# A change to a kernel

A Trainium2 kernel in Tile. Each change is traced through the code before it is run; then its result is given, and at the end why.

## The inputs

From the reference program:

~~~python
D_MODEL = 1024
BATCH = 1
SEQ = 512
DEPTH = 2
PLE_DIM = 256
GRID_W = 64
EPS = 1e-6
ROPE_THETA = 10000.0
HA = 4
DH_A = 64
DV_A = 2 * DH_A
WIDTH_A = HA * DV_A
QBLK = 128
CB = 512
CONV_W = 31
HC = 8
DC = 64
WIDTH_C = HC * DC
NA_KR = 8
NA_KC = 16
D_FF = int(math.ceil(8 * D_MODEL / 3 / 256) * 256)
COLS = [
    HA * 2 * DH_A,
    HA * 2 * DH_A,
    WIDTH_A,
    2 * CB,
    WIDTH_C,
    WIDTH_C,
    WIDTH_C,
    3 * D_MODEL,
]
SPLITS = list(np.cumsum(COLS)[:-1].tolist())
D_IN = int(sum(COLS))
kernel_name = "hybrid_diffattn_conformer_natten_block"
_drawn_inputs = setup_inputs
def setup_inputs(seed: int = 0) -> dict:
    key = jax.random.key(seed)
    ks = iter(jax.random.split(key, 32))
    L, D = DEPTH, D_MODEL
    def nrm(shape, scale):
        return jax.random.normal(next(ks), shape, jnp.float32) * scale
    def gain(shape):
        return 1.0 + nrm(shape, 0.02)
    return {
        "x": nrm((BATCH, SEQ, D), 1.0),
        "p": nrm((DEPTH, BATCH, SEQ, PLE_DIM), 1.0),
        "norm_mix": gain((L, D)),
        "w_in": nrm((L, D, D_IN), D ** -0.5),
        "lam_q1": nrm((L, DH_A), 0.1),
        "lam_k1": nrm((L, DH_A), 0.1),
        "lam_q2": nrm((L, DH_A), 0.1),
        "lam_k2": nrm((L, DH_A), 0.1),
        "subln_g": gain((L, DV_A)),
        "conv_w": nrm((L, CONV_W, 1, CB), CONV_W ** -0.5),
        "conv_b": nrm((L, CB), 0.02),
        "cln_g": gain((L, CB)),
        "cln_b": nrm((L, CB), 0.02),
        "rpb": nrm((L, HC, 2 * NA_KR - 1, 2 * NA_KC - 1), 0.02),
        "w_br_a": nrm((L, WIDTH_A, D), WIDTH_A ** -0.5),
        "w_br_b": nrm((L, CB, D), CB ** -0.5),
        "w_br_c": nrm((L, WIDTH_C, D), WIDTH_C ** -0.5),
        "w_o": nrm((L, D, D), D ** -0.5),
        "norm_ffn": gain((L, D)),
        "w_ffn_gate": nrm((L, D, D_FF), D ** -0.5),
        "w_ffn_up": nrm((L, D, D_FF), D ** -0.5),
        "w_ffn_down": nrm((L, D_FF, D), D_FF ** -0.5),
        "norm_ple": gain((L, D)),
        "w_ple_in": nrm((L, PLE_DIM, D), PLE_DIM ** -0.5),
        "w_ple_gate": nrm((L, D, D), D ** -0.5),
        "norm_final": gain((D,)),
    }
def setup_inputs(seed=0):
    import zlib
    import numpy as np
    out = dict(_drawn_inputs(seed))
    spreads = {}
    factors = {'norm_mix': 2.743,
     'subln_g': 5.781,
     'conv_b': 3.297,
     'cln_g': 5.805,
     'cln_b': 6.187,
     'rpb': 8.0,
     'norm_ffn': 3.454,
     'norm_ple': 8.0,
     'norm_final': 2.804}
    for name, (base, spread) in spreads.items():
        noise = np.random.default_rng([zlib.crc32(name.encode()), seed]).standard_normal(out[name].shape)
        drawn = base * np.exp(spread * noise) if base else spread * noise
        out[name] = __import__('jax').numpy.asarray(drawn.astype(out[name].dtype))
    for name, factor in factors.items():
        out[name] = (out[name] * factor).astype(out[name].dtype)
    return out
~~~

## The kernel

This version passes the check below. Parts that the changes do not touch are left out, as marked.

~~~python
import math
import numpy as np
import concourse.bass as bass
import concourse.bacc as bacc
import concourse.tile as tile
from concourse import mybir
from concourse.bass_utils import run_bass_kernel_spmd
from concourse.masks import make_identity
F32 = mybir.dt.float32
F32R = mybir.dt.float32r
I32 = mybir.dt.int32
AF = mybir.ActivationFunctionType
ALU = mybir.AluOpType
AX = mybir.AxisListType
PSUM = bass.MemoryType.PSUM
DRAM = bass.MemoryType.DRAM
P = 128
L = 2
S = 512
GW = 64
GR = 8
D = 1024
KD = 8
HA = 4
HC = 8
CB = 512
CONV_W = 31
HALO = CONV_W // 2
NA_KR = 8
NA_KC = 16
NW = 256
KEY0 = (0, 64, 192, 256)
PLE = 256
DFF = 2816
NFB = DFF // P
HB = NFB // 2
EPS = 1e-6
OFF_QA, OFF_KA, OFF_VA, OFF_GLU = 0, 512, 1024, 1536
OFF_QC, OFF_KC, OFF_VC, OFF_G = 2560, 3072, 3584, 4096
FILL = -1.0e30
PAR_L = 8 + 8 + 8 + 1 + 4 + 4 + 4 + 4 * CONV_W
PAR = L * PAR_L + 8
WARM = 10
BG = dict(glu=2, natten=3, diff=1, gatec=2, branchc=1, gateb=5, mergea=4, mergea2=2)
FIRST = (["v"] * 4 + ["pt"] * 2 + ["y", "b"], ["y"] * 5 + ["pt"] * 2 + ["b"])
EARLY = 6
GAP = 144
BACC = dict(dynamic_dma_scratch_size=1024)
def lam_init(i):
    return 0.8 - 0.6 * math.exp(-0.3 * i)
class Net:
    def __init__(self, nc, tc, a):
        self.nc, self.tc, self.a = nc, tc, a
        self.uid = 0
        self.phase = "pre"
        self.act_set = None
        self.act_now = []
        self.act_prev = []
        self.live = []
# ... lines 60 to 63 left out
        self.chunks = 0
        self.col = self.rb = self.xin = None
    def run(self, gen):
        e = [self.now, gen, self.phase]
        self.live.append(e)
        self.step(e)
        return e
    def step(self, e):
        ph, self.phase = self.phase, e[2]
        try:
            e[0] = self.now + next(e[1])
            e[2] = self.phase
        except StopIteration:
            self.live.remove(e)
        self.phase = ph
    def tick(self):
        self.now += 1
        for e in list(self.live):
            while e in self.live and e[0] <= self.now:
                self.step(e)
        if self.queue and max(self.free, self.queue[0][0]) <= self.now:
            _, gen, ph, gap = self.queue.pop(0)
            self.free = self.now + gap
            old, self.phase = self.phase, ph
            self.run(gen)
            self.phase = old
    def later(self, gen, delay, gap):
        self.queue.append((self.now + delay, gen, self.phase, gap))
    def drain(self, e):
        while e in self.live:
            self.step(e)
    def chunk(self):
        self.chunks += 1
        if self.chunks % 4 == 0:
            self.tick()
    def ready(self, fn):
        if self.rb is not None:
            fn()
        else:
            self.wait.append((self.phase, fn))
    def nm(self, s):
        self.uid += 1
        return f"{self.phase}_{s}_{self.uid}"
    def sb(self, tag, shape, dt=F32, bufs=None):
        return self.pool.tile(shape, dt, name=self.nm(tag), tag=tag, bufs=bufs or self.bufs[tag])
    def parts_of(self, tag, shape, n, dt=F32):
        t = self.sb(tag, [P, n, *shape], dt)
        return [t[:, k] for k in range(n)]
    def ps(self, tag, shape=(P, 512), dt=F32):
        return self.psum.tile(list(shape), dt, name=self.nm(tag), tag=tag, bufs=self.pbufs[tag])
    def act(self, out, in_, func, table=None, **kw):
        i = self.nc.scalar.activation(out, in_, func, **kw)
        if table is not None:
            if table != self.act_set:
                self.act_prev, self.act_now, self.act_set = self.act_now, [], table
            for q in self.act_prev:
                self.tc.add_manual_dep(
                    i.ins, q,
                    mybir.DependencyInfo(mybir.DependencyClass.NoSync, mybir.DependencyReason.DATA),
                    reason="table",
                )
            self.act_now.append(i.ins.name)
        return i
    def tt(self, out, a, b, op):
        return self.nc.vector.tensor_tensor(out, a, b, op)
    def stt(self, out, a, s, b, op0, op1):
        return self.nc.vector.scalar_tensor_tensor(out, a, s, b, op0, op1)
    def split(self, hi, lo, src):
        self.act(hi, src, AF.Copy)
        self.tt(lo, src, hi.bitcast(F32), ALU.subtract)
    def weights(self, ap, n):
        with self.tc.high_priority(offset=min(self.w_ahead, self.tc.cur_priority - self.p0)):
            raw = self.sb("wr", [P, 1024])
            hi = self.sb("wh", [P, 1024], F32R)
            lo = self.sb("wl", [P, 1024], F32R)
            self.nc.sync.dma_start(raw[:, :n], ap[:, :n])
            self.split(hi[:, :n], lo[:, :n], raw[:, :n])
        return hi, lo
    def mm3(self, out, wh, wl, ah, al, first, last):
        mm = self.nc.tensor.matmul
        mm(out, wh, ah, start=first, stop=False)
        mm(out, wh, al, start=False, stop=False)
        mm(out, wl, ah, start=False, stop=last)
    def gemm(self, out, ap, acts, first=True, last=True):
        n = len(acts)
        for o in range(0, n, 8):
            c = min(8, n - o)
            wh, wl = self.weights(ap[:, o * P:(o + c) * P], c * P)
            for k in range(c):
                s = slice(k * P, (k + 1) * P)
                h = self.halves(acts[o + k])
                self.mm3(out, wh[:, s], wl[:, s], h[0], h[1],
                         first and o + k == 0, last and o + k == n - 1)
                self.chunk()
    def pair(self, outs, aps, acts):
        ws = [self.weights(ap, 1024) for ap in aps]
        n = len(acts)
        for ks in (range(n - 1), (n - 1,)):
            for out, (wh, wl) in zip(outs, ws):
                for k in ks:
                    s = slice(k * P, (k + 1) * P)
                    self.mm3(out, wh[:, s], wl[:, s], *self.halves(acts[k]), k == 0, k == n - 1)
                    self.chunk()
    def norm(self, sq, n, waits, done, spread=True, eps=None):
        nc = self.nc
        yield waits[0]
        st = self.ps("tr", (P, 4, P))
        for c in range(4):
            nc.tensor.transpose(st[:, c, :], sq[:, c * P:(c + 1) * P], self.ident)
        sm = self.sb("sm", [P, 4])
        nc.vector.tensor_reduce(out=sm, in_=st, op=ALU.add, axis=AX.X)
        ms = self.sb("sm", [P, 4])
        if eps is None:
            nc.vector.tensor_scalar(ms, sm, 1.0 / n, EPS, ALU.mult, ALU.add)
        else:
            self.stt(ms, sm, 1.0 / n, eps, ALU.mult, ALU.add)
        col = self.sb("rc", [P, 4])
        nc.gpsimd.tensor_tensor(col, ms, self.power, ALU.pow)
        yield waits[1]
        bc = self.ps("tr", (P, 4, P))
        for c in range(4):
            nc.tensor.transpose(bc[:, c, :], col[:, c:c + 1].to_broadcast([P, P]), self.ident)
        bc = bc.rearrange("p a b -> p (a b)")
        done(col, self.spread(bc) if spread else bc)
    def rows(self, col, rb):
        self.col, self.rb = col, rb
        wait, self.wait = self.wait, []
        for ph, fn in wait:
            old, self.phase = self.phase, ph
            fn()
            self.phase = old
        if self.xin:
            self.renorm = self.run(self.scaled(self.xin))
            self.xin = None
    def scaled(self, xs):
        for k, x in enumerate(xs):
            yield 1
            self.tt(x, x, self.rb, ALU.mult)
            self.hs.append(self.operand(x, self.par(self.i, "mix", k), "h"))
    def main_norm(self, sq, waits=(2, 2), x=None):
        self.col = self.rb = None
        self.xin, self.hs = x, []
        self.run(self.norm(sq, D, waits, self.rows))
    def spread(self, bc):
        r = self.sb("r", [P, 512])
        self.act(r, bc, AF.Copy)
        return r
    def operand(self, x, g, h):
        if h == "b":
            h = self.sb(h, [P, 512], F32R), self.sb(h, [P, 512], F32R)
        elif isinstance(h, str):
            h = self.sb(h, [P, 2, 512], F32R)
        hi, lo = self.halves(h)
        self.act(hi, x, AF.Copy, scale=g)
        self.stt(lo, x, g, hi.bitcast(F32), ALU.mult, ALU.subtract)
        return h
    def halves(self, h):
        return h if isinstance(h, tuple) else (h[:, 0, :], h[:, 1, :])
    def norm_chunk(self, k, x, g, tag, st):
        if k == KD - 1:
            self.sumsq(k, x, st)
        h = self.operand(x, g, tag)
        if k < KD - 1:
            self.sumsq(k, x, st)
        return h
    def sumsq(self, k, x, st):
        if k == 0:
            st.append(self.sb("ss", [P, 512]))
            self.act(st[0], x, AF.Square)
        else:
            q = self.sb("t", [P, 512])
            self.act(q, x, AF.Square)
            self.tt(st[0], st[0], q, ALU.add)
    def build(self):
        nc, tc, a = self.nc, self.tc, self.a
        self.bufs = dict(wr=3, wh=3, wl=3, h=8, qk=2, kh=2, v=4, pt=2, y=5, z=5, x=4, t=7, rp=4,
                         e=4, a=3, r=3, ss=1, sm=8, rc=4, b=2, s=8)
        self.bg, self.w_ahead = BG, 400
        self.pbufs = dict(mm=3, sc=2, tr=2, av=1)
        with tc.tile_pool(name="sb", bufs=1) as self.pool, \
                tc.tile_pool(name="ps", bufs=1, space=PSUM) as self.psum, \
                tc.tile_pool(name="dr", bufs=1, space=DRAM) as dram:
            xs = dram.tile([KD, P, 512], F32, name="xs")
            self.pis = dram.tile([KD, P, 512], F32, name="pis")
            with tc.manual_schedule(engines={mybir.EngineType.PE}):
                h = self.opening()
                xsrc = a["xT"]
                for i in range(L):
                    h = self.layer(i, h, xsrc, xs)
                    xsrc = xs
    def opening(self):
        nc, a = self.nc, self.a
        self.parts = self.sb("par", [P, PAR], bufs=1)
        self.small()
        mix = slice(0, KD)
        xc = [t for _ in range(KD // 2) for t in self.parts_of("x", [512], 2)]
        nc.sync.dma_start(xc[0], a["xT"][0])
        nc.scalar.dma_start(self.parts[:, mix], a["par"][:, mix])
        self.consts()
        warm = self.ps("av")
        for _ in range(WARM):
            nc.tensor.matmul(warm, self.zero_r, self.zero_r[:, None, :].to_broadcast([P, 4, P]),
                             start=True, stop=True)
        blocks = []
        lows = [t for _ in range(2) for t in self.parts_of("qk", [1024], 2, F32R)]
        raws = {"t": [self.sb("t", [P, P]) for _ in range(4)],
                "rp": [self.sb("rp", [P, 384]) for _ in range(4)],
                "e": [self.sb("e", [P, 512]) for _ in range(4)]}
        for m in range(4):
            src = a["w_in"][0, (OFF_GLU + (0 if m % 2 else CB)) // P + m // 2]
            blocks.append((src, self.sb("y", [P, 1024], F32R), lows[m],
                           self.ps("sc" if m == 3 else "mm")))
        self.first = [b[3] for b in blocks]
        h, st = [], []
        self.i, self.phase = 0, "glu"
        for k in range(KD):
            if k > 1:
                nc.sync.dma_start(xc[k], a["xT"][k])
            pieces = {0: (0, P, "t"), 1: (P, 512, "rp"), 4: (512, 1024, "e")}
            if k == 0:
                nc.scalar.dma_start(raws["t"][0], blocks[0][0][:, 0:P])
                nc.scalar.dma_start(xc[1], a["xT"][1])
                nc.scalar.dma_start(self.parts[:, KD:], a["par"][:, KD:])
            h.append(self.operand(xc[k], self.par(0, "mix", k), FIRST[0][k]))
            if k in pieces:
                c0, c1, tag = pieces[k]
                for m, (src, wh, wl, _) in enumerate(blocks):
                    raw = raws[tag][m]
                    if k or m:
                        nc.sync.dma_start(raw, src[:, c0:c1])
                    self.split(wh[:, c0:c1], wl[:, c0:c1], raw)
            s = slice(k * P, k * P + P)
# ... lines 296 to 303 left out
        self.p0 = self.tc.cur_priority
        return h
    def small(self):
        for tag in ("ident", "ones"):
            self.sb(tag, [P, P], bufs=1)
        for tag in ("onesr", "zeror"):
            self.sb(tag, [P, P], F32R, bufs=1)
        for tag, n in (("b", 2 * NW), ("s", 10), ("sm", 8), ("rc", 4)):
            self.sb(tag, [P, n])
        for tag, n in (("lam", 2 * L), ("nlam", L), ("subg", L), ("power", 4)):
            self.sb(tag, [P, n], bufs=1)
        self.sb("gap", [P, GAP], bufs=1)
    def par(self, i, name, k=0):
        off = {"mix": 0, "ffn": 8, "ple": 16, "sub": 24, "cb": 25, "lg": 29, "lb": 33, "cw": 37}
        c = L * PAR_L + k if name == "fin" else i * PAR_L + off[name] + k
        return self.parts[:, c:c + 1]
# ... lines 320 to 341 left out
        self.act(ls, ls, AF.Exp, table="exp")
# ... lines 343 to 350 left out
    def layer(self, i, h, xsrc, xs):
# ... lines 352 to 374 left out
        self.diff_in(3, sd, ya)
        for m in range(1, KD):
            self.gate_c(acc, m)
        for m in range(2):
            self.gate_b(gb, m, AF.Copy, None)
        for g in acc + gb:
            self.act(g, g, AF.Sigmoid, table="sigmoid")
        self.branch_c(acc, yc)
        for m in range(2, 4):
            self.gate_b(gb, m, AF.Sigmoid, "sigmoid")
        self.merge_a(ya, acc)
        conv = self.run(self.conv(cs, yb))
        pairs = self.inputs()
        for m in range(4, KD):
            self.gate_b(gb, m, AF.Sigmoid, "sigmoid")
            for n in ((0, 1), (2,), (3, 4), (5,))[m - 4]:
                self.input_block(pairs, n)
        self.drain(conv)
        mg = self.merge_b(yb, acc, gb)
        x, h = self.w_o(mg, xsrc)
        h = self.ffn(h, x)
        return self.ple(h, x, xs, self.inputs())
    def proj(self, col0, tag="mm"):
        if self.first:
            return self.first.pop(0)
        ps = self.ps(tag)
        self.gemm(ps, self.a["w_in"][self.i, col0 // P], self.h)
        return ps
    def glu(self, zs):
        self.phase = "glu"
        if not self.first:
            self.first = [self.ps("mm") for _ in range(2)]
            self.pair(self.first, [self.a["w_in"][self.i, (OFF_GLU + o) // P] for o in (CB, 0)], self.h)
        nc = self.nc
        for j in range(4):
            sg, ta = self.sb("t", [P, 512]), self.sb("t", [P, 512])
            z = self.sb("z", [P, GW + 2 * HALO, GR])
            zs.append(z)
            pg = self.proj(OFF_GLU + CB + j * P, "sc" if self.i == 0 and j == 2 else "mm")
            def gate(pg=pg, sg=sg):
                self.tt(sg, pg, self.rb, ALU.mult)
                self.act(sg, sg, AF.Sigmoid, table="sigmoid")
            self.ready(gate)
            pa = self.proj(OFF_GLU + j * P)
            def value(j=j, pa=pa, sg=sg, ta=ta, z=z):
# ... lines 420 to 442 left out
    def background(self, after, n):
        ph, self.phase = self.phase, "conv"
        for _ in range(n):
            i = next(self.todo, None)
            if i is not None:
                self.tc.add_manual_dep(
                    i.ins, after.ins.name,
                    mybir.DependencyInfo(mybir.DependencyClass.NoSync, mybir.DependencyReason.DATA),
                    reason="background")
        self.phase = ph
    def conv(self, cs, ys):
        self.phase = "conv"
        nc, i = self.nc, self.i
        for _ in self.todo:
# ... lines 457 to 462 left out
        mu = self.ps("tr")
        nc.tensor.matmul(mu, self.ones, sm, start=True, stop=True)
        st = []
        for j, c in enumerate(cs):
            self.stt(c, mu, -1.0 / CB, c, ALU.mult, ALU.add)
            self.sumsq(j, c, st)
        def done(col, rb):
            for j, c in enumerate(cs):
                self.tt(c, c, rb, ALU.mult)
                sg = self.sb("t", [P, 512])
                self.act(sg, c, AF.Sigmoid, table="sigmoid",
                         scale=self.par(i, "lg", j), bias=self.par(i, "lb", j))
                self.nc.vector.tensor_scalar(c, c, self.par(i, "lg", j), self.par(i, "lb", j),
                                             ALU.mult, ALU.add)
                if j % 2 == 0:
                    two = self.parts_of("qk", [2, 512], 2, F32R)
                y = two[j % 2]
                self.tt(c, c, sg, ALU.mult)
                self.split(y[:, 0, :], y[:, 1, :], c)
                ys.append(y)
        yield from self.norm(st[0], CB, (3, 1), done)
    def values(self, ap, parts):
        mm = self.nc.tensor.matmul
        accs = [self.ps("mm", (P, 2, 256)) for _ in range(2)]
# ... lines 487 to 509 left out
    def natten_in(self, pr, st, ys):
        self.phase = "natten"
        st4 = self.sb("qk", [P, 4, 512], F32R)
# ... lines 513 to 516 left out
            nat, low = self.sb("kh", [P, 512], F32R), self.sb("t", [P, 512], F32R)
# ... lines 518 to 527 left out
        for n in range(4):
            self.later(self.natten_unit(pr, n // 2, n % 2, st4, k2, st, box, ys[pr]), 5, 1)
    def stack(self, nat, low, one, two):
        for n, part in enumerate((nat, low)):
            for st, r in ((one, 64 * n), (two, 64 - 64 * n)):
                for u in range(2):
                    if st is not None:
                        self.nc.sync.dma_start(st[r:r + 64, u].bitcast(F32),
                                               part[64 * u:64 * u + 64].bitcast(F32))
    def natten_v(self, g, st):
        self.phase = "natten"
        def parts(v, a):
            v = v.rearrange("p (u a b c) -> p u a b c", u=2, b=2, c=64)
            a = a.rearrange("p (u a c) -> p u a c", u=2, c=64)
            return [(v[:, u, :, u], v[:, u, :, 1 - u], a[:, u]) for u in range(2)]
# ... lines 543 to 547 left out
        st["v", g] = vs, vd
    def natten_unit(self, pr, half, u, st4, k2, st, box, y):
        nc, i = self.nc, self.i
        mm = nc.tensor.matmul
        head = 2 * pr + u
        b = self.sb("b", [P, 2, NW])
        with self.tc.high_priority(offset=100):
# ... lines 555 to 559 left out
            sc = self.ps("sc", (P, NW))
# ... lines 561 to 575 left out
        for t, (_, own) in enumerate(es):
            self.act(own, own, AF.Copy, scale=m[:, 4 + t:5 + t])
        yield 2
        pt = self.ps("tr", (P, 2, 256))
        pt2 = self.ps("tr", (P, P))
        p2 = self.sb("a", [P, P], F32R)
        for t, (e, _) in enumerate(es):
# ... lines 583 to 593 left out
        pp = self.sb("pt", [P, 2, 2, 256], F32R)
# ... lines 595 to 600 left out
            box[half] = self.ps("av", (P, 2, 256))
        av = box[half][:, u]
# ... lines 603 to 612 left out
    def gate_c(self, acc, m):
        self.phase = "gatec"
        ps = self.proj(OFF_G + 2 * D + m * P)
        if m % 2 == 0:
            acc += self.parts_of("x", [512], 2)
        self.background(self.act(acc[m], ps, AF.Copy), self.bg["gatec"])
    def branch_c(self, acc, ys):
        self.phase = "branchc"
        for m in range(KD):
            ps = self.ps("mm")
            self.gemm(ps, self.a["w_br_c"][self.i, m], ys)
            self.background(self.tt(acc[m], acc[m], ps, ALU.mult), self.bg["branchc"])
    def merge_a(self, ys, acc):
        self.phase = "mergea"
        for m in range(KD):
            ps = self.proj(OFF_G + m * P)
            g = self.sb("t", [P, 512])
            self.background(self.act(g, ps, AF.Sigmoid, table="sigmoid"), self.bg["mergea"])
            pb = self.ps("mm")
            self.gemm(pb, self.a["w_br_a"][self.i, m], ys)
            self.tt(g, g, pb, ALU.mult)
            self.background(self.tt(acc[m], acc[m], g, ALU.add), self.bg["mergea2"])
    def gate_b(self, gs, m, func, table):
        self.phase = "gateb"
        ps = self.proj(OFF_G + D + m * P)
        if m % 2 == 0:
            gs += self.parts_of("v", [512], 2)
        self.background(self.act(gs[m], ps, func, table=table), self.bg["gateb"])
    def merge_b(self, ys, acc, gs):
        self.phase = "mergeb"
        out = []
        for m in range(KD):
            pb = self.ps("mm")
            self.gemm(pb, self.a["w_br_b"][self.i, m], ys)
            self.tt(gs[m], gs[m], pb, ALU.mult)
            self.tt(acc[m], acc[m], gs[m], ALU.add)
            mg = self.sb("y" if m < 5 else "v", [P, 2, 512], F32R)
            self.split(mg[:, 0, :], mg[:, 1, :], acc[m])
            out.append(mg)
        return out
    def scores(self, out, st4, k2, u, qs, ks):
        for n, st in enumerate((st4[:, 2 + u], k2[:, u])):
            self.nc.tensor.matmul(out, st4[:, u, qs], st[:, ks], start=n == 0, stop=n == 1)
    def diff_in(self, head, st, ys):
        self.phase = "diff"
        if head == 0:
            st["tabs"] = []
            for t in range(2):
                c = self.sb("r", [P, 512])
                self.nc.sync.dma_start(c, self.a["rope"][t])
                st["tabs"].append(c)
        st4 = self.sb("qk", [P, 4, 512], F32R)
        k2 = self.sb("x", [P, 2, 512], F32R)
        for s, off in enumerate((OFF_QA, OFF_KA)):
            ps = self.proj(off + head * P)
            raw, rot = self.sb("rp", [P, 512]), self.sb("rp", [P, 512])
            self.act(raw, ps, AF.Copy, scale=1.0 if s else 0.125)
            for b in range(4):
                o = b ^ 1
                self.nc.sync.dma_start(rot[32 * b:32 * b + 32], raw[32 * o:32 * o + 32])
            self.background(self.tt(raw, raw, st["tabs"][0], ALU.mult), self.bg["diff"])
            self.tt(rot, rot, st["tabs"][1], ALU.mult)
            self.tt(raw, raw, rot, ALU.add)
            nat, low = self.sb("kh", [P, 512], F32R), raw.bitcast(F32R)
            self.split(nat, low, raw)
            self.stack(nat, low, st4[:, 2 * s:2 * s + 2], k2 if s else None)
        box = dict(s0=self.sb("sm", [P, 4]))
        for qt in range(4):
            self.later(self.diff_unit(head, qt, st4, k2, st, box, ys), 6 if head else 7, 2)
    def diff_v(self, g, st):
        self.phase = "diff"
        st["v", g] = self.values(self.a["w_va"][self.i, g], lambda v, a: ((v[:, 0:256], v[:, 256:512], a),))
    def diff_unit(self, head, qt, st4, k2, st, box, ys):
        nc, i = self.nc, self.i
        half, t = qt // 2, qt % 2
        box[qt] = self.probs(st4, k2, qt, box["s0"])
        if t == 0:
            return
        yield 3
        ats = [box[2 * half], box[2 * half + 1]]
        pps = []
        for kp in range(2):
            pt = self.ps("tr", (P, 2, 256))
# ... lines 696 to 700 left out
            pp = self.sb("pt", [P, 2, 2, 256], F32R)
# ... lines 702 to 705 left out
            box["av"] = self.ps("av")
        av = box["av"]
        cs = slice((head % 2) * P, (head % 2) * P + P)
        for kp in range(2):
# ... lines 710 to 720 left out
        self.act(o, av, AF.Copy, scale=self.subg[:, i:i + 1])
        def done(col, bc):
            self.tt(o, o, bc, ALU.mult)
            y = self.sb("y", [P, 2, 512], F32R)
            self.split(y[:, 0, :], y[:, 1, :], o)
            ys.append(y)
        yield from self.norm(sq, P, (1, 2), done, spread=False, eps=eps)
    def probs(self, st4, k2, qt, s0):
        nc, i = self.nc, self.i
        qs = slice(qt * P, (qt + 1) * P)
        m = self.sb("s", [P, 10])
        es = []
        for u in range(2):
            sc = self.ps("sc")
            self.scores(sc, st4, k2, u, qs, slice(0, 512))
            nc.vector.tensor_reduce(out=m[:, u:u + 1], in_=sc, op=ALU.max, axis=AX.X, negate=True)
            e = self.sb("e" if u else "a", [P, 512])
            self.act(e, sc, AF.Exp, table="exp", bias=m[:, u:u + 1],
                     accum_out=m[:, 3:4] if u else s0[:, qt:qt + 1])
            es.append(e)
        nc.vector.reciprocal(m[:, 4:5], m[:, 3:4])
        self.stt(m[:, 5:6], m[:, 4:5], self.nlam[:, i:i + 1], s0[:, qt:qt + 1],
                 ALU.mult, ALU.mult)
        self.stt(es[0], es[1], m[:, 5:6], es[0], ALU.mult, ALU.add)
        return es[0]
    def w_o(self, mg, xsrc):
        self.phase = "wo"
        xs, h, st = [], [], []
        for m in range(KD):
            if m % 2 == 0:
                two = self.parts_of("x", [512], 2)
            xo = two[m % 2]
            self.nc.sync.dma_start(xo, xsrc[m])
            if m == 0:
                both = [self.ps("mm") for _ in range(2)]
                self.pair(both, self.a["w_o"][self.i, 0:2], mg)
            if m < 2:
                ps = both[m]
            else:
                ps = self.ps("mm")
                self.gemm(ps, self.a["w_o"][self.i, m], mg)
            self.tt(xo, xo, ps, ALU.add)
            h.append(self.norm_chunk(m, xo, self.par(self.i, "ffn", m), "h", st))
            xs.append(xo)
        self.main_norm(st[0])
        return xs, h
    def ffn(self, h, x):
        self.phase = "ffn"
        i = self.i
        st, hn = [], []
        for half in range(2):
            mids = []
            for f in range(HB):
                fb = half * HB + f
                g = self.sb("t", [P, 512])
                md = self.sb((["z"] * 5 + ["y"] * 5 + ["pt"])[f], [P, 2, 512], F32R)
                mids.append(md)
                pg, pu = self.ps("mm"), self.ps("mm")
                if fb == 0:
                    self.pair((pg, pu), (self.a["w_fg"][i, fb], self.a["w_fu"][i, fb]), h)
                else:
                    self.gemm(pg, self.a["w_fg"][i, fb], h)
                def gate(pg=pg, g=g):
                    self.tt(g, pg, self.rb, ALU.mult)
                    self.act(g, g, AF.Silu, table="silu")
                    self.tt(g, g, self.rb, ALU.mult)
                self.ready(gate)
                if fb:
                    self.gemm(pu, self.a["w_fu"][i, fb], h)
                def up(pu=pu, g=g, md=md):
                    self.tt(g, g, pu, ALU.mult)
                    self.split(md[:, 0, :], md[:, 1, :], g)
                self.ready(up)
            for m in range(KD):
                ps = self.ps("mm")
                self.gemm(ps, self.a["w_fd"][i, half, m], mids)
                self.tt(x[m], x[m], ps, ALU.add)
                if half:
                    if m in (0, 2):
                        two = self.parts_of("qk", [2, 512], 2, F32R)
                    hn.append(self.norm_chunk(m, x[m], self.par(i, "ple", m),
                                              two[m % 2] if m < 4 else "v", st))
        self.main_norm(st[0])
        return hn
    def inputs(self):
        self.phase = "pin"
        pairs = []
        for k in range(2):
            r = self.sb("t", [P, 512])
            self.nc.sync.dma_start(r, self.a["pT"][self.i, k])
            hi, lo = self.sb("e", [P, 512], F32R), self.sb("e", [P, 512], F32R)
            self.split(hi, lo, r)
            pairs.append((hi, lo))
        return pairs
    def input_block(self, pairs, m):
        self.phase = "pin"
        ps = self.ps("sc")
        self.gemm(ps, self.a["w_pi"][self.i, m], pairs)
        o = self.sb("t", [P, 512])
        self.act(o, ps, AF.Copy)
        self.nc.sync.dma_start(self.pis[m], o)
    def embedded(self, m):
        t = self.sb("a", [P, 512])
        self.nc.sync.dma_start(t, self.pis[m])
        return t
    def ple(self, h, x, xs, pairs):
        self.phase = "ple"
        nc, i = self.nc, self.i
        last = i == L - 1
        hn, st = [], []
        for m in range(KD - 2 * last):
            g = self.sb("t", [P, 512])
            if m < EARLY:
                pi = self.embedded(m)
            if m != 1:
                pg = self.ps("mm")
            if m == 0:
                nxt = self.ps("mm")
                self.pair((pg, nxt), (self.a["w_pg"][i, 0], self.a["w_pg"][i, 1]), h)
            elif m == 1:
                pg = nxt
            else:
                self.gemm(pg, self.a["w_pg"][i, m], h)
            def gate(pg=pg, g=g):
                self.tt(g, pg, self.rb, ALU.mult)
                self.act(g, g, AF.Sigmoid, table="sigmoid")
            self.ready(gate)
            if last and m == 3:
                self.gains()
            if m >= EARLY:
                pi = self.ps("sc")
                self.gemm(pi, self.a["w_pi"][i, m], pairs)
            def rest(m=m, pi=pi, g=g):
                self.tt(g, g, pi, ALU.mult)
                self.tt(x[m], x[m], g, ALU.add)
                if last:
                    hn.append(self.sb("h", [P, 512]))
                    self.act(hn[m], x[m], AF.Copy, scale=self.par(0, "fin", m))
                    self.sumsq(m, x[m], st)
                else:
                    nc.sync.dma_start(xs[m], x[m])
                    hn.append(self.norm_chunk(m, x[m], self.par(i + 1, "mix", m), FIRST[1][m], st))
            self.ready(rest)
        if last:
            return self.final(h, x[KD - 2:], pairs, hn, st[0])
        self.i = i + 1
        self.main_norm(st[0], (3, 2), x=x)
        return hn
    def gains(self):
        o = self.ps("tr", (P, 2, P))
        for u in range(2):
            g = self.par(0, "fin", KD - 2 + u)
            self.nc.tensor.transpose(o[:, u], g.to_broadcast([P, P]), self.ident)
        self.gain = self.sb("b", [P, 2 * P])
        self.act(self.gain, o.rearrange("p a b -> p (a b)"), AF.Copy)
    def final(self, h, x, pairs, hn, most):
        nc, i, mm = self.nc, self.i, self.nc.tensor.matmul
        def side_by_side(src, k0, n):
            raw = self.sb("wr", [P, n, 2, P])
            hi, lo = self.sb("wh", [P, n, 2 * P], F32R), self.sb("wl", [P, n, 2 * P], F32R)
            with self.tc.high_priority(offset=self.w_ahead):
                for b in range(2):
                    nc.sync.dma_start(raw[:, :, b], src[KD - 2 + b][:, k0 * P:(k0 + n) * P]
                                      .rearrange("p (a b) -> p a b", b=P))
                self.split(hi, lo, raw.rearrange("p a b c -> p a (b c)"))
            return [(hi[:, k], lo[:, k]) for k in range(n)]
# ... lines 887 to 889 left out
        rows = [self.sb("y", [P, D]) for _ in range(4)]
        def products(out, ws, acts, t, ks):
            ts = slice(t * P, (t + 1) * P)
            for k in ks:
                hi, lo = self.halves(acts[k])
                a, z = k == 0, k == len(acts) - 1
                mm(out, hi[:, ts], ws[k][0], start=a, stop=False)
                mm(out, hi[:, ts], ws[k][1], start=False, stop=False)
                mm(out, lo[:, ts], ws[k][0], start=False, stop=z)
        def turn(tag, src, t):
            o = self.ps(tag, (P, 4, P))
            for u, a in enumerate(src):
                nc.tensor.transpose(o[:, u], a[:, t * P:(t + 1) * P], self.ident)
            return o.rearrange("p a b -> p (a b)")
# ... lines 904 to 920 left out
        def store(t):
            col, two = columns[t], pair[t]
            r, out = rows[t], self.a["out"][t * P:(t + 1) * P]
            self.act(r[:, 0:512], low[t], AF.Copy, scale=col)
            nc.scalar.dma_start(out[:, 0:512], r[:, 0:512])
            self.stt(r[:, 768:], vs[t], col, self.gain, ALU.mult, ALU.mult)
            nc.vector.tensor_scalar(r[:, 512:768], two[:, 0:256], col, None, ALU.mult)
            nc.sync.dma_start(out[:, 512:], r[:, 512:])
        pair, low, pgs, vs, columns = [], [], [], [], []
        places = ("av", "mm", "av", "sc")
        def inputs(t):
            pis.append(self.ps("sc", (P, 256)))
            products(pis[t], wi, pairs, t, range(2))
        def chunks(t):
            pair.append(turn("tr", (hn[4], hn[5], x[0], x[1]), t))
        pis = []
        for t in range(4):
            pg = self.ps("mm", (P, 256))
# ... lines 939 to 948 left out
                sums = self.ps("mm", (P, 4))
# ... lines 950 to 969 left out
        return None
def _blocks(w):
    k, m = w.shape[-2:]
    lead = w.shape[:-2]
    n = len(lead)
    w = w.reshape(*lead, k // P, P, m // P, P)
    w = w.transpose(*range(n), n + 2, n + 1, n, n + 3)
    return np.ascontiguousarray(w).reshape(*lead, m // P, P, (k // P) * P)
def _vblocks(w):
    w = w.reshape(L, KD, P, 2, 256).transpose(0, 3, 2, 1, 4)
    return np.ascontiguousarray(w).reshape(L, 2, P, KD * 256)
def _heads(w):
    w = w.reshape(L, D, 2, 2, 2, 64).transpose(0, 1, 2, 4, 3, 5)
    return w.reshape(L, D, 512)
def _cols(v):
    v = v.reshape(-1, v.shape[-1])
    return v.reshape(v.shape[0], -1, P).transpose(2, 0, 1).reshape(P, -1)
def _token_order():
    t = np.arange(S)
    return (t % GR) * GW + t // GR
def _rope_tables():
    inv = np.float32(1.0) / (10000.0 ** (np.arange(0, 64, 2) / 64)).astype(np.float32)
    ang = np.arange(S, dtype=np.float32)[:, None] * inv[None, :]
    ang = np.concatenate([ang, ang], axis=-1)
    cos, sin = np.cos(ang), np.sin(ang)
    sin[:, :32] = -sin[:, :32]
    n = _token_order()
    return np.ascontiguousarray(
        np.stack([np.concatenate([c[n].T, c[n].T], axis=0) for c in (cos, sin)])).astype(np.float32)
def _bias_tiles(rpb):
    t = np.arange(S)
    w, r = t // GR, t % GR
    cs = np.clip(w - NA_KC // 2, 0, GW - NA_KC)
    out = np.full((L, HC, 4, P, NW), FILL, dtype=rpb.dtype)
    for qt in range(4):
        q = np.arange(qt * P, (qt + 1) * P)
        k = np.arange(NW) + KEY0[qt]
        ro = r[k][None, :] - r[q][:, None] + NA_KR - 1
        co = w[k][None, :] - w[q][:, None] + NA_KC - 1
        ok = (w[k][None, :] >= cs[q][:, None]) & (w[k][None, :] < cs[q][:, None] + NA_KC)
        out[:, :, qt] = np.where(ok, rpb[:, :, np.where(ok, ro, 0), np.where(ok, co, 0)],
                                 out[:, :, qt])
    out = out.reshape(L, HC, 2, 2, P, NW).transpose(0, 1, 2, 4, 3, 5)
    return np.ascontiguousarray(out)
def _layout(v):
    n = _token_order()
    f = {k: np.asarray(a) for k, a in v.items()}
    w_in = f["w_in"]
    par = []
    for i in range(L):
        par += [_cols(f["norm_mix"][i]), _cols(f["norm_ffn"][i]), _cols(f["norm_ple"][i]),
                _cols(f["subln_g"][i]), _cols(f["conv_b"][i]), _cols(f["cln_g"][i]),
                _cols(f["cln_b"][i]),
                f["conv_w"][i, :, 0, :].reshape(CONV_W, 4, P).transpose(2, 1, 0).reshape(P, -1)]
    par.append(_cols(f["norm_final"]))
    lam = np.stack([np.stack([f["lam_q1"], f["lam_q2"]]), np.stack([f["lam_k1"], f["lam_k2"]])])
    down = f["w_ffn_down"].reshape(L, 2, HB * P, D)
    return {
        "xT": np.ascontiguousarray(f["x"][0][n].T).reshape(KD, P, S),
        "pT": np.ascontiguousarray(f["p"][:, 0][:, n].transpose(0, 2, 1)).reshape(L, 2, P, S),
        "par": np.ascontiguousarray(np.concatenate(par, axis=1)),
        "lam": np.ascontiguousarray(np.broadcast_to(lam.reshape(1, 2, 2 * L * 64), (P, 2, 2 * L * 64))),
        "rope": _rope_tables(),
        "bias": _bias_tiles(f["rpb"]),
        "w_in": _blocks(w_in),
        "w_va": _vblocks(w_in[:, :, OFF_VA:OFF_VA + 512]),
        "w_vc": _vblocks(_heads(w_in[:, :, OFF_VC:OFF_VC + 512])),
        "w_br_a": _blocks(f["w_br_a"]),
        "w_br_b": _blocks(f["w_br_b"]),
        "w_br_c": _blocks(f["w_br_c"]),
        "w_o": _blocks(f["w_o"]),
        "w_fg": _blocks(f["w_ffn_gate"]),
        "w_fu": _blocks(f["w_ffn_up"]),
        "w_fd": _blocks(down),
        "w_pi": _blocks(f["w_ple_in"]),
        "w_pg": _blocks(f["w_ple_gate"]),
    }
def kernel(**inputs):
    arrays = _layout(inputs)
    nc = bacc.Bacc("TRN2", target_bir_lowering=False, num_devices=1, **BACC)
    a = {n: nc.dram_tensor(n, x.shape, mybir.dt.from_np(x.dtype), kind="ExternalInput").ap()
         for n, x in arrays.items()}
    a["out"] = nc.dram_tensor("out", (S, D), F32, kind="ExternalOutput").ap()
    with tile.TileContext(nc) as tc:
        Net(nc, tc, a).build()
    r = run_bass_kernel_spmd(nc, [arrays], core_ids=[0])
    o = r.results[0]["out"].reshape(S, D)
    out = np.empty((1, S, D), dtype=o.dtype)
    out[0][_token_order()] = o
    return out
~~~

## The check

Each version is built for the chip and then run in the instruction-level simulator with its race detector on. The run must end, and the outputs must be finite and agree with the reference within bounds. A version can fail by a data race, a semaphore race, a deadlock, NaN or inf, wrong values, a read of memory that it has not written, or a refusal by the build. The simulator fills memory that was never written with NaN and refuses most reads of bytes that still belong to an earlier tile. Tile gives a tile its slot at its first write; tiles of one tag take their slots in the order in which the code first writes them, while other ready work may be reordered; a deadlock over slots is found when the kernel is built.

## Change 1, to the kernel above

~~~diff
--- before.py
+++ after.py
@@ -33,7 +33,9 @@
 PLE = 256
 DFF = 2816
 NFB = DFF // P
-HB = NFB // 2
+STEPS = NFB // 2
+PARTS = ((0, 4), (4, 8), (8, 11))
+KP = KD // 2
 EPS = 1e-6
 OFF_QA, OFF_KA, OFF_VA, OFF_GLU = 0, 512, 1024, 1536
 OFF_QC, OFF_KC, OFF_VC, OFF_G = 2560, 3072, 3584, 4096
@@ -43,7 +45,7 @@
 WARM = 10
 BG = dict(glu=2, natten=3, diff=1, gatec=2, branchc=1, gateb=5, mergea=4, mergea2=2)
 FIRST = (["v"] * 4 + ["pt"] * 2 + ["y", "b"], ["y"] * 5 + ["pt"] * 2 + ["b"])
-EARLY = 6
+FILL_IN = ((6, 7), (4, 5))
 GAP = 144
 BACC = dict(dynamic_dma_scratch_size=1024)
 def lam_init(i):
@@ -236,7 +238,7 @@
             self.tt(st[0], st[0], q, ALU.add)
     def build(self):
         nc, tc, a = self.nc, self.tc, self.a
-        self.bufs = dict(wr=3, wh=3, wl=3, h=8, qk=2, kh=2, v=4, pt=2, y=5, z=5, x=4, t=7, rp=4,
+        self.bufs = dict(wr=3, wh=3, wl=3, h=8, qk=2, kh=2, v=4, pt=2, y=5, z=5, x=4, t=7, rp=2,
                          e=4, a=3, r=3, ss=1, sm=8, rc=4, b=2, s=8)
         self.bg, self.w_ahead = BG, 400
         self.pbufs = dict(mm=3, sc=2, tr=2, av=1)
@@ -267,7 +269,7 @@
         blocks = []
         lows = [t for _ in range(2) for t in self.parts_of("qk", [1024], 2, F32R)]
         raws = {"t": [self.sb("t", [P, P]) for _ in range(4)],
-                "rp": [self.sb("rp", [P, 384]) for _ in range(4)],
+                "rp": [t[:, 0:384] for _ in range(2) for t in self.parts_of("rp", [512], 2)],
                 "e": [self.sb("e", [P, 512]) for _ in range(4)]}
         for m in range(4):
             src = a["w_in"][0, (OFF_GLU + (0 if m % 2 else CB)) // P + m // 2]
@@ -388,12 +390,13 @@
         for m in range(4, KD):
             self.gate_b(gb, m, AF.Sigmoid, "sigmoid")
             for n in ((0, 1), (2,), (3, 4), (5,))[m - 4]:
-                self.input_block(pairs, n)
+                if n not in FILL_IN[i]:
+                    self.input_block(pairs, n)
         self.drain(conv)
         mg = self.merge_b(yb, acc, gb)
         x, h = self.w_o(mg, xsrc)
-        h = self.ffn(h, x)
-        return self.ple(h, x, xs, self.inputs())
+        h = self.ffn(h, x, pairs)
+        return self.ple(h, x, xs, pairs)
     def proj(self, col0, tag="mm"):
         if self.first:
             return self.first.pop(0)
@@ -665,7 +668,7 @@
         k2 = self.sb("x", [P, 2, 512], F32R)
         for s, off in enumerate((OFF_QA, OFF_KA)):
             ps = self.proj(off + head * P)
-            raw, rot = self.sb("rp", [P, 512]), self.sb("rp", [P, 512])
+            raw, rot = self.parts_of("rp", [512], 2)
             self.act(raw, ps, AF.Copy, scale=1.0 if s else 0.125)
             for b in range(4):
                 o = b ^ 1
@@ -745,7 +748,8 @@
         return es[0]
     def w_o(self, mg, xsrc):
         self.phase = "wo"
-        xs, h, st = [], [], []
+        xs, st = [], []
+        ts = [None] * KP
         for m in range(KD):
             if m % 2 == 0:
                 two = self.parts_of("x", [512], 2)
@@ -760,42 +764,178 @@
                 ps = self.ps("mm")
                 self.gemm(ps, self.a["w_o"][self.i, m], mg)
             self.tt(xo, xo, ps, ALU.add)
-            h.append(self.norm_chunk(m, xo, self.par(self.i, "ffn", m), "h", st))
+            if m == KD - 1:
+                self.sumsq(m, xo, st)
+            if m % 2 == 0:
+                ts[m // 2] = self.halves_in(m // 2, xo)
+            else:
+                self.halves_out(ts[m // 2], xo)
+            if m < KD - 1:
+                self.sumsq(m, xo, st)
             xs.append(xo)
         self.main_norm(st[0])
-        return xs, h
-    def ffn(self, h, x):
+        return xs, [t["out"] for t in ts]
+    def halves_in(self, kp, x):
+        if kp == 2:
+            big = [self.sb("qk", [P, 8, 256], F32R) for _ in range(2)]
+            hi, lo = [[(b[:, 0:4], 0, 4), (b[:, 4:7], 4, 7)] for b in big]
+        else:
+            tag = "v" if kp == 3 else "h"
+            four = [self.sb(tag, [P, 4, 256], F32R) for _ in range(4)]
+            hi, lo = [[(b[0], 0, 4), (b[1][:, 0:3], 4, 7)] for b in (four[0:2], four[2:4])]
+        raw = [t[:, j].bitcast(F32) for t, a, z in lo for j in range(z - a)]
+        other = self.sb("t", [P, 256])
+        g = self.par(self.i, "ffn", 2 * kp)
+        self.act(raw[0], x[:, 0:256], AF.Copy, scale=g)
+        self.act(other, x[:, 256:], AF.Copy, scale=g)
+        self.tt(raw[3], raw[0], other, ALU.subtract)
+        out = [(h[:, j], l[:, j]) for (h, a, z), (l, _, _) in zip(hi, lo) for j in range(z - a)]
+        return dict(kp=kp, raw=raw, other=other, hi=hi, lo=lo, out=out)
+    def halves_out(self, t, x):
+        raw = t["raw"]
+        g = self.par(self.i, "ffn", 2 * t["kp"] + 1)
+        self.act(raw[1], x[:, 0:256], AF.Copy, scale=g)
+        self.act(raw[6], x[:, 256:], AF.Copy, scale=g)
+        self.stt(raw[2], raw[3], -1.0, raw[6], ALU.mult, ALU.subtract)
+        self.tt(raw[4], raw[6], t["other"], ALU.subtract)
+        self.stt(raw[5], raw[2], -1.0, raw[1], ALU.mult, ALU.subtract)
+        for (h, _, _), (l, _, _) in zip(t["hi"], t["lo"]):
+            self.act(h, l.bitcast(F32), AF.Copy)
+            self.tt(l, l.bitcast(F32), h.bitcast(F32), ALU.subtract)
+    def seven(self, step):
+        nc, w = self.nc, self.a["w_gu"][self.i, step]
+        def load(src, plus=None):
+            r = self.sb("wr", [P, 1024])
+            nc.sync.dma_start(r, src)
+            if plus is not None:
+                nc.gpsimd.dma_start(r, plus, accum_op=ALU.add)
+            return r
+        def add(a, b):
+            r = self.sb("rp", [P, 1024])
+            self.tt(r, a, b, ALU.add)
+            return r
+        def parted(raw):
+            hi = self.sb("wh", [P, 2, KP, P], F32R)
+            lo = self.sb("wl", [P, 2, KP, P], F32R)
+            raw = raw.rearrange("p (a k c) -> p a k c", a=2, c=P)
+            self.split(hi, lo, raw)
+            return hi, lo
+        with self.tc.high_priority(offset=min(self.w_ahead, self.tc.cur_priority - self.p0)):
+            s1 = load(w[1, 0], w[1, 1])
+            a11 = load(w[0, 0])
+            s2 = add(s1, a11)
+            o11 = parted(a11)
+            a12 = load(w[0, 1])
+            s4 = add(s2, a12)
+            o12 = parted(a12)
+            if step:
+                o2, o1 = parted(s2), parted(s1)
+            else:
+                o1, o2 = parted(s1), parted(s2)
+            ops = [o11, o12, o2, o1]
+            ops.append(parted(load(w[1, 0], w[0, 0])))
+            ops.append(parted(load(w[1, 1])))
+            ops.append(parted(s4))
+        return ops
+    def product(self, bank, op, ts, j, kps, first):
+        mm = self.nc.tensor.matmul
+        hi, lo = op
+        for kp in kps:
+            th, tl = ts[kp][j]
+            for u in range(2):
+                begin = first and kp == 0 and u == 0
+                for n, (w, t) in enumerate(((hi, th), (hi, tl), (lo, th))):
+                    mm(bank[:, u], w[:, u, kp], t, start=begin and n == 0, stop=False,
+                       skip_group_check=True)
+            self.chunk()
+    def gate_up(self, step, ts):
+        g = [self.sb("y" if step % 2 else "pt", [P, 2, 512]) for _ in range(2)]
+        banks = {}
+        ops = self.seven(step)
+        left, right = slice(0, 256), slice(256, 512)
+        def bank(tag, name):
+            banks[name] = self.ps(tag, (P, 2, 256))
+            return banks[name]
+        def run(name, j, kps=range(KP), first=False):
+            self.phase = "ffn"
+            self.product(banks[name], ops[j], ts, j, kps, first)
+        if step == 0:
+            for name, tag, j in (("x", "sc", 0), ("y", "tr", 1), ("z", "av", 3)):
+                bank(tag, name)
+                run(name, j, range(KP - 1), True)
+            run("x", 0, (KP - 1,))
+        else:
+            bank("sc", "x")
+            run("x", 0, first=True)
+        self.act(g[0][:, :, left], banks["x"], AF.Copy)
+        yield
+        if step == 0:
+            run("y", 1, (KP - 1,))
+        else:
+            bank("tr", "y")
+            run("y", 1, first=True)
+        self.tt(g[0][:, :, left], g[0][:, :, left], banks["y"], ALU.add)
+        yield
+        run("x", 2)
+        self.act(g[0][:, :, right], banks["x"], AF.Copy)
+        if step == 0:
+            run("z", 3, (KP - 1,))
+        else:
+            bank("av", "z")
+            run("z", 3, first=True)
+        run("x", 4)
+        self.act(g[1][:, :, right], banks["x"], AF.Copy, scale=-1.0)
+        self.tt(g[1][:, :, right], g[1][:, :, right], banks["z"], ALU.subtract)
+        yield
+        run("x", 5)
+        self.act(g[1][:, :, left], banks["x"], AF.Copy, scale=-1.0)
+        self.mids[2 * step + 1] = self.mid(2 * step + 1, g[1])
+        run("z", 6)
+        self.tt(g[0][:, :, right], g[0][:, :, right], banks["z"], ALU.add)
+        self.mids[2 * step] = self.mid(2 * step, g[0])
+    def mid(self, f, g):
+        md = self.sb("z" if f % 8 < 5 else "y", [P, 2, 512], F32R)
+        gate, up = g[:, 0], g[:, 1]
+        def done():
+            self.tt(gate, gate, self.rb, ALU.mult)
+            self.act(gate, gate, AF.Silu, table="silu")
+            self.tt(gate, gate, up, ALU.mult)
+            self.split(md[:, 0, :], md[:, 1, :], gate)
+        self.ready(done)
+        return md
+    def ffn(self, ts, x, pairs):
         self.phase = "ffn"
         i = self.i
         st, hn = [], []
-        for half in range(2):
-            mids = []
-            for f in range(HB):
-                fb = half * HB + f
-                g = self.sb("t", [P, 512])
-                md = self.sb((["z"] * 5 + ["y"] * 5 + ["pt"])[f], [P, 2, 512], F32R)
-                mids.append(md)
-                pg, pu = self.ps("mm"), self.ps("mm")
-                if fb == 0:
-                    self.pair((pg, pu), (self.a["w_fg"][i, fb], self.a["w_fu"][i, fb]), h)
+        self.mids = {}
+        steps = [self.gate_up(n, ts) for n in range(STEPS)]
+        next(steps[0])
+        for p, (first, end) in enumerate(PARTS):
+            for n in range(first, end):
+                if n == first and p:
+                    pass
                 else:
-                    self.gemm(pg, self.a["w_fg"][i, fb], h)
-                def gate(pg=pg, g=g):
-                    self.tt(g, pg, self.rb, ALU.mult)
-                    self.act(g, g, AF.Silu, table="silu")
-                    self.tt(g, g, self.rb, ALU.mult)
-                self.ready(gate)
-                if fb:
-                    self.gemm(pu, self.a["w_fu"][i, fb], h)
-                def up(pu=pu, g=g, md=md):
-                    self.tt(g, g, pu, ALU.mult)
-                    self.split(md[:, 0, :], md[:, 1, :], g)
-                self.ready(up)
+                    next(steps[n])
+                next(steps[n])
+                if n + 1 < STEPS:
+                    next(steps[n + 1])
+                else:
+                    self.input_block(pairs, FILL_IN[i][0])
+                self.phase = "ffn"
+                next(steps[n], None)
+            if end < STEPS:
+                next(steps[end])
+            else:
+                self.input_block(pairs, FILL_IN[i][1])
+            self.phase = "ffn"
+            mids = [self.mids[f] for f in range(2 * first, 2 * end)]
             for m in range(KD):
                 ps = self.ps("mm")
-                self.gemm(ps, self.a["w_fd"][i, half, m], mids)
-                self.tt(x[m], x[m], ps, ALU.add)
-                if half:
+                self.gemm(ps, self.a[f"w_fd{p}"][i, m], mids)
+                d = self.sb("t", [P, 512])
+                self.tt(d, ps, self.rb, ALU.mult)
+                self.tt(x[m], x[m], d, ALU.add)
+                if p == len(PARTS) - 1:
                     if m in (0, 2):
                         two = self.parts_of("qk", [2, 512], 2, F32R)
                     hn.append(self.norm_chunk(m, x[m], self.par(i, "ple", m),
@@ -830,8 +970,7 @@
         hn, st = [], []
         for m in range(KD - 2 * last):
             g = self.sb("t", [P, 512])
-            if m < EARLY:
-                pi = self.embedded(m)
+            pi = self.embedded(m)
             if m != 1:
                 pg = self.ps("mm")
             if m == 0:
@@ -847,9 +986,6 @@
             self.ready(gate)
             if last and m == 3:
                 self.gains()
-            if m >= EARLY:
-                pi = self.ps("sc")
-                self.gemm(pi, self.a["w_pi"][i, m], pairs)
             def rest(m=m, pi=pi, g=g):
                 self.tt(g, g, pi, ALU.mult)
                 self.tt(x[m], x[m], g, ALU.add)
@@ -1023,7 +1159,8 @@
                 f["conv_w"][i, :, 0, :].reshape(CONV_W, 4, P).transpose(2, 1, 0).reshape(P, -1)]
     par.append(_cols(f["norm_final"]))
     lam = np.stack([np.stack([f["lam_q1"], f["lam_q2"]]), np.stack([f["lam_k1"], f["lam_k2"]])])
-    down = f["w_ffn_down"].reshape(L, 2, HB * P, D)
+    gu = np.stack([f["w_ffn_gate"], f["w_ffn_up"]])
+    gu = gu.reshape(2, L, KP, 2, P, STEPS, 2, P).transpose(1, 5, 6, 3, 4, 0, 2, 7)
     return {
         "xT": np.ascontiguousarray(f["x"][0][n].T).reshape(KD, P, S),
         "pT": np.ascontiguousarray(f["p"][:, 0][:, n].transpose(0, 2, 1)).reshape(L, 2, P, S),
@@ -1038,9 +1175,9 @@
         "w_br_b": _blocks(f["w_br_b"]),
         "w_br_c": _blocks(f["w_br_c"]),
         "w_o": _blocks(f["w_o"]),
-        "w_fg": _blocks(f["w_ffn_gate"]),
-        "w_fu": _blocks(f["w_ffn_up"]),
-        "w_fd": _blocks(down),
+        "w_gu": np.ascontiguousarray(gu).reshape(L, STEPS, 2, 2, P, 2 * KP * P),
+        **{f"w_fd{p}": _blocks(f["w_ffn_down"][:, 2 * a * P:2 * z * P])
+           for p, (a, z) in enumerate(PARTS)},
         "w_pi": _blocks(f["w_ple_in"]),
         "w_pg": _blocks(f["w_ple_gate"]),
     }
~~~

### Trace

1. Hunks in order.
 - Constants: `HB` becomes `STEPS`=11, plus `PARTS`, `KP`=4. `EARLY` gives way to `FILL_IN`.
 - `build`: tag `rp` goes from 4 to 2 slots.
 - `opening`: `rp` raws become halves of two tiles.
 - `layer`: some `input_block` calls are skipped, and `pairs` is passed to `ffn` and `ple`.
 - `diff_in`: `raw, rot` share one `rp` tile.
 - `w_o`: `halves_in`/`halves_out` write seven operand combinations per chunk pair, into tags `h`, `qk`, `v`, with `t` as temporary.
 - - `seven`, `product`, `gate_up`, `mid`, new `ffn`: tags, among others, `wr`, `rp`, `wh`, `wl`, `y`, `pt`, `z`, and `t` for `d`; PSUM `sc`, `tr`, `av`, `mm`; an accumulating DMA from GpSimd.
 - `ple`: always uses `embedded`.
 - Host: `w_gu`, `w_fd0..2`.

2. Space. `rp` was 4 × 2048 B = 8192 B; now the largest tile is `[P, 1024]`, 2 × 4096 B = 8192 B. `[P, 4, 256]` is 4096 B, equal to the `[P, 2, 512]` that `h` and `v` already hold. `[P, 8, 256]` is 8192 B, equal to `qk`'s `[P, 4, 512]`. `g` in `pt`/`y` is 4096 B, as before. No growth.

3. Do the seven products give the right matrix? `w_gu` has axes (L, step, output half, contraction half, P, gate/up, KP, P), so `w[a, b]` is block A(a+1)(b+1). Operands: s1 = A21+A22, s2 = s1+A11, s4 = s2+A12, op 4 = A21+A11.
 Activations, with T1 = B12-B11, T2 = B22-T1: raw0 = B11, raw1 = B21, raw6 = B22, raw3 = -T1, raw2 = -T2, raw4 = B22-B12, raw5 = T2-B21.
 - g[0] left = A11·B11 + A12·B21, right.
 - x after op 2 is A11B11 - s2T2; g[0] right adds z = -s1T1 + s4B22, which expands to A11B12 + A12B22.
 - g[1] right is -(x after op 4) - z with z = -s1T1, which is the fourth block; g[1] left is -(x after op 5), the third.
 The signs agree. Moving `rb` from `up` to `d` is sound: it scales each token, and tokens stay on the free axis through the down product.

4. PSUM bits. In `product` only `kp == 0 and u == 0 and n == 0` carries `start`. Is the `u=1` half then added to stale data? The PSUM page of the Trainium skill states that such a first matmul clears the bits of the whole 2 KiB bank on the quadrants it writes, so the first write of `bank[:, 1]` overwrites. `[P, 2, 256]` fp32 is exactly one bank. The later `run("x", 2)` adds to bits already set, after a tracked read by `act`. This closes.

5. Operand slots in `w_o`. `h`: pairs 0 and 1 take 4+4 = 8 of 8. `qk`: pair 2 takes 2 of 2, after `merge_b` has consumed `yb`. `v`: pair 3 wants 4, while `mg[5..7]` hold three until the last gemm of `w_o`. At m=6 only `four[2]` is first written (`raw[0]`, `raw[3]`), in the slot of `gs[6:8]`. `four[3]` and the hi tiles are written at m=7 after `ps` of gemm 7, the last reader of `mg`. No cycle here.

6. Slots of `g` and `mids`. Order on `y` in part 0: g(3)[0], md5, g(3)[1], md7, md6, exactly five, g(1) being free by then. `z` takes md1, md0, md3, md2, md4. `pt` holds two for even steps. All fit.

7. `e` and `pis`. Pairs hold the four `e` slots to the end of the layer; the printed `ffn` and `ple` use no other `e`. Layer 0 writes blocks 0..5, then 6 and 7; layer 1 writes 0..3, then 4 and 5. `ple` reads 0..7 and 0..5. Each read has its writer.

8. Weight slots inside a part: `wh`=`wl`=3. `seven` emits all seven `parted` calls at once, in the first segment of `gate_up`. For step ≥ 1 the order is o11, o12, o2, o1, op4, op5, op6. PE order in the loop is y1(n), x2, z3, x4 of n, x0(n+1), then x5 and z6 of n. After x4, op4's slot is free and o11(n+1) takes it; x0(n+1) needs only o11. Then x5 and z6 release the rest. No cycle. Step 0 emits o1 before o2 because its third product is op 3; o11, o12, o1 fill three slots, and o2 follows x0's last part. This closes too.

9. Weight slots at the part boundary. At n=3, `next(steps[4])` runs the first segment: all seven `wh` tiles of step 4 are emitted, and PE gets x0(4). Then the last segment of step 3 follows. After the loop, `if end < STEPS: next(steps[end])` runs y1(4). Then `self.gemm(ps, self.a[f"w_fd{p}"][i, m], mids)` calls `weights`, emitting a new `wh` tile, the eighth after o11(4). Only later, at n=4 of part 1, does `next(steps[n])` emit x2(4).
 Three slots by hand:
 - o11, o2, o1 take slots as step 3's tiles leave.
 - x0(4) frees o11's slot, and o12 takes it.
 - y1(4) frees o12's slot, and op4 takes it.
 - Live now: o2, o1, op4. op5 needs one of these released.
 - o2's only reader on PE is x2(4), o1's is z3(4), op4's is x4(4).

10. Can the down gemm get its tile anyway? Within one tag, first writes follow code order, so the `wh` of `w_fd0` waits behind op5 and op6. PE is under `manual_schedule(engines={mybir.EngineType.PE})`, so its instructions keep the written order: the down matmuls precede x2(4). Thus down waits for its `wh`, that waits for op5, op5 waits for the release of o2, o2 waits for x2(4), and x2(4) is behind down on PE. Could priority help? `high_priority` in `seven` only moves the step's splits earlier, which fills the slots sooner. The same holds for `wl`. The cycle closes in part 0 of layer 0 and does not depend on timing.

11. Remaining places. `load(..., plus)` adds through `nc.gpsimd.dma_start(r, plus, accum_op=ALU.add)`; the DMA page of the Trainium skill allows accumulate only from GpSimd and asks for a wait on the earlier DMA. Both write the tile `r`, so Tile orders them. Whether `dynamic_dma_scratch_size=1024` is enough for its descriptors is not settled by the printed code. The `input_block` at step 10 takes op4's slot after x4 and precedes x5, whose op5 is already placed, so it is harmless.

12. Weighing. Arithmetic, PSUM bits and SBUF space hold. The GpSimd scratch is only a possible fault. The cycle over the three `wh`/`wl` slots at the first part boundary is certain from the written order and would be found at build time. The forecast is a deadlock.

Verdict before the run: it deadlocks (chance of passing: 8 in 100).

### Result

The version deadlocked.

~~~text
DeadlockException: Deadlock detected!
Tile ple_a_1419_8633 (needed by I-8634, InstDMACopy from kernel.py::964) is waiting for a slot of tag 'a' of pool 'sb' (bufs=3); all of that tag's slots are held by ple_a_1389_8481, ple_a_1407_8574, ple_a_1411_8588.
Tile ffn_wh_1065_5959 (needed by I-5961, InstActivation from kernel.py::117) is waiting for a slot of tag 'wh' of pool 'sb' (bufs=3); all of that tag's slots are held by ffn_wh_1057_5942, ffn_wh_1059_5946, ffn_wh_1062_5953.
Tile ffn_wr_1084_6150 (needed by I-6153, InstDMACopy from kernel.py::141) is waiting for a slot of tag 'wr' of pool 'sb' (bufs=3); all of that tag's slots are held by ffn_wr_1064_5957, ffn_wr_1074_6082, ffn_wr_1079_6116.
If the tiles on a line above must be live at the same time, raise bufs= for their tag or give some of them another tag.
  line 1190, in kernel: with tile.TileContext(nc) as tc:
~~~

## Trying a fix

Steps 9 and 10 found this. `ffn_wh_1065` is step 4's op5; holders 1057, 1059 and 1062 are its o2, o1 and op4. A repair must create o2 to op6 after the boundary's down gemms, yet keep the early x0 and y1.

~~~diff
--- before.py
+++ after.py
@@ -829,13 +829,18 @@
             s4 = add(s2, a12)
             o12 = parted(a12)
-            if step:
-                o2, o1 = parted(s2), parted(s1)
-            else:
-                o1, o2 = parted(s1), parted(s2)
-            ops = [o11, o12, o2, o1]
-            ops.append(parted(load(w[1, 0], w[0, 0])))
-            ops.append(parted(load(w[1, 1])))
-            ops.append(parted(s4))
-        return ops
+        ops = [o11, o12]
+        def rest():
+            with self.tc.high_priority(offset=min(self.w_ahead, self.tc.cur_priority - self.p0)):
+                if step:
+                    o2, o1 = parted(s2), parted(s1)
+                else:
+                    o1, o2 = parted(s1), parted(s2)
+                ops.extend((o2, o1))
+                ops.append(parted(load(w[1, 0], w[0, 0])))
+                ops.append(parted(load(w[1, 1])))
+                ops.append(parted(s4))
+        if step == 0:
+            rest()
+        return ops, rest
     def product(self, bank, op, ts, j, kps, first):
         mm = self.nc.tensor.matmul
@@ -852,5 +857,5 @@
         g = [self.sb("y" if step % 2 else "pt", [P, 2, 512]) for _ in range(2)]
         banks = {}
-        ops = self.seven(step)
+        ops, rest = self.seven(step)
         left, right = slice(0, 256), slice(256, 512)
         def bank(tag, name):
@@ -877,4 +882,6 @@
         self.tt(g[0][:, :, left], g[0][:, :, left], banks["y"], ALU.add)
         yield
+        if step:
+            rest()
         run("x", 2)
         self.act(g[0][:, :, right], banks["x"], AF.Copy)
~~~

Across the down gemms no `wh` or `wl` slot stays held, since x0 and y1 free o11 and o12. One `wr` slot keeps s1, leaving two for down, and two `rp` slots keep s2 and s4, which down does not need. Inside a part each tag's order is unchanged, and no tile grows. Hidden faults remain possible: the GpSimd scratch, the left-out lines of `final`, and the precision of the seven-product form. A pass is more likely than not. Chance of passing: 72 in 100.

The patched version was refused by the build.

~~~text
DOES NOT COMPILE: [INTERNAL_ERROR] [NCC_INLA001] Unhandled exception with message: === BIR verification failed ===
Reason: Instruction output is consumed by FP32r matmult I-5069 but is not rounded to FP32r
Instruction: I-4734
Opcode: Activation
Instruction Source: (Activation: I-4734)Source Kernel "kernel:"File "kernel.py",line 117
Output index: 0
Argument AP:
Access Pattern: [[1024,128],[1,256]]
Offset: 0
Memory Location: {wo_h_879_4731}@SB<0,184320>(128x4096)#Internal DebugInfo: <wo_h_879_4731||[128, 4, 256]>
[cut]
~~~

### A second try, on top of the first

The first fault is gone: the schedule was built, and a refusal that the deadlock hid now shows. The message, cut at its end, names I-4734, an activation whose output of 256 columns at offset 0 lies in `wo_h_879`, shape [128, 4, 256]. That is `self.act(raw[0], x[:, 0:256], AF.Copy, scale=g)`: `raw` is `t[:, j].bitcast(F32)` on the `lo` tiles. `product` later reads the same tile as FP32r operand `tl`. The rounded `self.tt(l, ...)` overwrites it in between, yet the verifier still counts the unrounded write as a producer. All seven combinations, in `h`, `qk` and `v`, share the slip. Rounding them at once would lose the low half, so they need F32 tiles of their own. Tag `rp` has two slots of 4096 B, idle between `diff_in` and `seven`.

~~~diff
--- before.py
+++ after.py
@@ -784,5 +784,6 @@
             four = [self.sb(tag, [P, 4, 256], F32R) for _ in range(4)]
             hi, lo = [[(b[0], 0, 4), (b[1][:, 0:3], 4, 7)] for b in (four[0:2], four[2:4])]
-        raw = [t[:, j].bitcast(F32) for t, a, z in lo for j in range(z - a)]
+        src = [self.sb("rp", [P, 4, 256]) for _ in range(2)]
+        raw = [src[j // 4][:, j % 4] for j in range(7)]
         other = self.sb("t", [P, 256])
         g = self.par(self.i, "ffn", 2 * kp)
@@ -791,5 +792,5 @@
         self.tt(raw[3], raw[0], other, ALU.subtract)
         out = [(h[:, j], l[:, j]) for (h, a, z), (l, _, _) in zip(hi, lo) for j in range(z - a)]
-        return dict(kp=kp, raw=raw, other=other, hi=hi, lo=lo, out=out)
+        return dict(kp=kp, src=src, raw=raw, other=other, hi=hi, lo=lo, out=out)
     def halves_out(self, t, x):
         raw = t["raw"]
@@ -800,7 +801,6 @@
         self.tt(raw[4], raw[6], t["other"], ALU.subtract)
         self.stt(raw[5], raw[2], -1.0, raw[1], ALU.mult, ALU.subtract)
-        for (h, _, _), (l, _, _) in zip(t["hi"], t["lo"]):
-            self.act(h, l.bitcast(F32), AF.Copy)
-            self.tt(l, l.bitcast(F32), h.bitcast(F32), ALU.subtract)
+        for r, (h, a, z), (l, _, _) in zip(t["src"], t["hi"], t["lo"]):
+            self.split(h, l, r[:, 0:z - a])
     def seven(self, step):
         nc, w = self.nc, self.a["w_gu"][self.i, step]
~~~

Every write to an operand tile of the products now has an F32R output, and the unrounded sums stay in `rp`, which no matmul reads. Two `[P, 4, 256]` tiles are 8192 B, exactly what `rp` has. Each pair frees both before the next; `seven(0)` needs them only after pair 3, whose `v` slots come with the last `w_o` gemm, so no cycle appears. Descriptor scratch of the accumulating DMA, left-out lines and precision remain open risks. Chance of passing: 77 in 100.

The patched version passed the check.

The run confirms both patches together; the second went untested alone, and the patched version was not run on a chip. The deadlock is cured. In the refused version the matmuls already read only rounded data, because the later `self.tt(l, ...)` replaced the unrounded sums. The `rp` tiles therefore change no value that a matmul reads; they only meet the verifier's rule.

"A repair must create o2 to op6" later is too strong: o2 and o1 could stay early, leaving one `wh` slot. Left-out lines keep "idle" for `rp` unproven. Step 1 onwards loses early emission of o2 to op6.

## Why change 1 failed

Two rules met, from the check text and from `manual_schedule`: the first writes of one tag, and the instructions on PE, keep written order. Splitting `gate_up` into segments let the down gemms stand between the tiles of a step and their readers.

In the original, each FFN weight tile was emitted just before the matmuls that read it, at most two at a time through `pair`, and no further weight tile was written in between.

The build's verifier adds a second rule: an activation like I-4734 that writes bytes which an FP32r matmul reads must write them rounded to FP32r, even where a later rounded write replaces them. The DMAs of `stack` copy already rounded data through F32 views into tiles that the matmuls read, and they pass. The original kept such sums apart: `operand` and `split` write only F32R outputs into the tiles that matmuls read.

On a chip. The build stops while the instructions are being ordered, so no program exists and nothing reaches a chip.

The trace in hindsight. The forecast was right about the failing version, and steps 9 and 10 decided it. A second fault lay behind the deadlock: the trace followed the space and slots of the `lo` tiles in steps 2 and 5, but no step asked which dtype `halves_in` and `halves_out` write into them.

Step 7 is false: "Pairs hold the four `e` slots to the end of the layer". In layer 0 their last reader is `input_block` for block 7 inside `ffn`; `ple` reads `pairs` only in layer 1, through `final`. Step 9 is false: "the eighth after o11(4)"; the down tile is eighth counting o11, seventh after it.

Step 11's doubt over GpSimd scratch is settled for the check: the patched version keeps the accumulating loads and passed. Step 3's "from `up`" is inexact: the `rb` multiply that moved was the last line of the original's `gate`.

To carry over. When a change splits a step into segments on an engine with fixed order, list each tag's first writes beside that engine's instructions at every phase boundary. Check that no tile of the next phase queues behind a tile that must still wait for a slot which only a later instruction of the unfinished step frees. Then check the dtype of every compute write to bytes that an FP32r matmul reads, including writes that are later replaced.
